# A change to a kernel

A Trainium2 kernel in Tile. Each change is traced through the code before it is run; then its result is given, and at the end why.

## The inputs

From the reference program:

~~~python
D_MODEL = 1024
BATCH = 1
SEQ = 512
DEPTH = 2
DEC_BATCH = 8
DEC_SEQ = 8
PAST_LEN = 2048
PAGE_SIZE = 128
N_EVEN = (DEPTH + 1) // 2
N_ODD = DEPTH // 2
CONV_A_DIM = D_MODEL // 2
CONV_A_WIDTH = 31
HEAD_DIM = 64
N_Q_HEADS = (D_MODEL // 2) // HEAD_DIM
N_KV_HEADS = N_Q_HEADS // 4
WINDOW = 128
ROPE_DIM = HEAD_DIM // 4
ROPE_THETA = 500000.0
IN_EVEN = 2 * CONV_A_DIM + (N_Q_HEADS + 2 * N_KV_HEADS) * HEAD_DIM
OUT_EVEN_IN = CONV_A_DIM + N_Q_HEADS * HEAD_DIM
D_INNER = 2 * D_MODEL
SSM_HEAD_DIM = 64
SSM_HEADS = D_INNER // SSM_HEAD_DIM
SSM_STATE = 128
SSM_GROUPS = 4
SSM_CONV_WIDTH = 4
SSM_CONV_DIM = D_INNER + 2 * SSM_GROUPS * SSM_STATE
IN_ODD = D_INNER + SSM_CONV_DIM + SSM_HEADS
SSD_CHUNK = 128
D_FF = ((8 * D_MODEL // 3 + 255) // 256) * 256
FFN_CONV_WIDTH = 3
EPS = 1e-6
kernel_name = "hybrid_conformer_swa_mamba2_convffn_step"
~~~

The reference program's inputs, by name, type and shape:

~~~text
x_prompt: float32 [1, 512, 1024]
x_sample: float32 [8, 8, 1024]
state_conv_a: float32 [1, 8, 30, 512]
cache_win_k: float32 [1, 8, 128, 2, 64]
cache_win_v: float32 [1, 8, 128, 2, 64]
state_conv_c: float32 [1, 8, 3, 3072]
state_ssm: float32 [1, 8, 32, 64, 128]
state_ffn_conv: float32 [2, 8, 2, 2816]
norm_mix_e: float32 [1, 1024]
w_in_e: float32 [1, 1024, 1792]
conv_a_w: float32 [1, 31, 512]
conv_a_b: float32 [1, 512]
ln_a_g: float32 [1, 512]
ln_a_b: float32 [1, 512]
q_norm_g: float32 [1, 64]
k_norm_g: float32 [1, 64]
sinks: float32 [1, 8]
w_out_e: float32 [1, 1024, 1024]
norm_mix_o: float32 [1, 1024]
w_in_o: float32 [1, 1024, 5152]
conv_c_w: float32 [1, 4, 3072]
conv_c_b: float32 [1, 3072]
dt_bias: float32 [1, 32]
a_log: float32 [1, 32]
d_skip: float32 [1, 32]
gnorm_c: float32 [1, 2048]
w_out_o: float32 [1, 2048, 1024]
norm_ffn: float32 [2, 1024]
w_gate: float32 [2, 1024, 2816]
w_up: float32 [2, 1024, 2816]
ffn_conv_w: float32 [2, 3, 2816]
ffn_conv_b: float32 [2, 2816]
w_down: float32 [2, 2816, 1024]
~~~

## The kernel

This version passes the check below. Parts that the changes do not touch are left out, as marked.

~~~python
import numpy as np
import concourse.bass as bass
import concourse.tile as tile
from concourse import mybir
F32 = mybir.dt.float32
F32R = mybir.dt.float32r
AF = mybir.ActivationFunctionType
ALU = mybir.AluOpType
ADD, SUB, MUL, MAX, MIN = ALU.add, ALU.subtract, ALU.mult, ALU.max, ALU.min
P = 128
NP = 512
T = 576
HB = 288
DM = 1024
NF = 22
EPS = 1e-6
NEG = -1.0e30
HALF = (slice(0, HB), slice(HB, T))
PARTS = ((0, 8), (8, 15), (15, 22))
PV, _n = {}, 0
for _name, _w in (
    ("norm_e", 8), ("norm_o", 8), ("norm_f0", 8), ("norm_f1", 8),
    ("ca_w", 4 * 31), ("ca_b", 4), ("ln_g", 4), ("ln_b", 4), ("q_g", 1), ("k_g", 1),
    ("fw0", NF * 3), ("fb0", NF), ("fw1", NF * 3), ("fb1", NF),
    ("cc_w", 24 * 4), ("cc_b", 24), ("dsk", 16), ("gn", 16),
    ("sink_p", 8), ("sink_s", 2), ("dtb", 32), ("alog", 32),
):
    PV[_name] = _n
    _n += _w
NPV = _n
CV, _n = {}, 0
for _name, _w in (
    ("ident", 128), ("prot", 128), ("blk64", 128), ("blk2", 2), ("tri", 128), ("amask", 256),
    ("smask", 2 * 192), ("tris", 64), ("bmat", 64), ("bsel", 8), ("selx", 256), ("selm", 128),
):
    CV[_name] = _n
    _n += _w
NCV = _n
class Builder:
    NSLOT = 56
    def __init__(self, nc, tc, d, stack):
        self.nc, self.tc, self.d = nc, tc, d
        self.const = stack.enter_context(tc.tile_pool(name="const", bufs=1))
        self.xp = stack.enter_context(tc.tile_pool(name="xp", bufs=1))
        self.wp = stack.enter_context(tc.tile_pool(name="wp", bufs=1))
        self.sp = stack.enter_context(tc.tile_pool(name="sp", bufs=1))
        self.mp = stack.enter_context(tc.tile_pool(name="mp", bufs=1))
        self.pp = stack.enter_context(tc.tile_pool(name="pp", bufs=1, space=bass.MemoryType.PSUM))
        self.dp = stack.enter_context(tc.tile_pool(name="dp", bufs=1, space=bass.MemoryType.DRAM))
        self.idle = list(range(self.NSLOT))
        self.used = {}
    def S(self, name, n=T, dt=F32, rows=P):
        i = self.idle.pop(0)
        t = self.sp.tile([rows, n], dt, tag=f"s{i}", bufs=1, name=name)
        self.used[id(t)] = (i, t)
        return t
    def free(self, *tiles):
        for t in tiles:
            if isinstance(t, (list, tuple)):
                self.free(*t)
            else:
                self.idle.append(self.used.pop(id(t))[0])
    def Z(self, name, n, rows=P, bufs=2):
        return self.mp.tile([rows, n], F32, tag=name, bufs=bufs, name=name)
    def ps(self, name="ps"):
        return self.pp.tile([P, 512], F32, tag="aux", bufs=4, name=name)
    def pm(self):
        return self.pp.tile([P, 512], F32, tag="mm", bufs=4, name="mm")
    def pv(self, name, i=0, n=1):
        o = PV[name] + i
        return self.par[:, o:o + n]
    def cv(self, name, i=0, n=None, rows=P):
        o = CV[name] + i
        return self.cst[0:rows, o:o + n]
    def setup(self):
        nc, d = self.nc, self.d
        self.par = self.const.tile([P, NPV], F32, name="par")
        nc.scalar.dma_start(self.par, d["par"])
        self.x = []
        for k in range(8):
            t = self.xp.tile([P, T], F32, tag=f"x{k}", bufs=1, name=f"x{k}")
            (nc.scalar if k % 2 else nc.sync).dma_start(t, d["x"][k])
            self.x.append(t)
        self.cst = self.const.tile([P, NCV], F32, name="cst")
        nc.scalar.dma_start(self.cst, d["cst"])
        self.o1024 = self.const.tile([P, P], F32, name="o1024")
        nc.gpsimd.memset(self.o1024, 1.0 / DM)
        self.o512 = self.const.tile([P, P], F32, name="o512")
        nc.gpsimd.memset(self.o512, 1.0 / 512)
        self.ones = self.const.tile([P, P], F32, name="ones")
        nc.gpsimd.memset(self.ones, 1.0)
        self.eps = self.const.tile([P, 1], F32, name="eps")
        nc.gpsimd.memset(self.eps, EPS)
        self.ident = self.cv("ident", 0, 128)
    def weights(self, src, n):
        nc = self.nc
        raw = self.wp.tile([P, 1024], F32, tag="wr", bufs=3, name="wr")
        nc.sync.dma_start(raw[:, :n], src)
        hi = self.wp.tile([P, 1024], F32R, tag="wh", bufs=3, name="wh")
        lo = self.wp.tile([P, 1024], F32R, tag="wl", bufs=3, name="wl")
        nc.scalar.activation(hi[:, :n], raw[:, :n], AF.Copy)
        nc.vector.tensor_tensor(lo[:, :n], raw[:, :n], hi[:, :n].bitcast(F32), op=SUB)
        return hi, lo
    def mm3(self, out, w, blocks, xs, sl, m=P):
        nc = self.nc
        hi, lo = w
        n = len(blocks)
        for i, (b, (xh, xl)) in enumerate(zip(blocks, xs)):
            ws = slice(b * m, (b + 1) * m)
            nc.tensor.matmul(out, hi[:, ws], xh[:, sl], start=i == 0, stop=False)
            nc.tensor.matmul(out, hi[:, ws], xl[:, sl], start=False, stop=False)
            nc.tensor.matmul(out, lo[:, ws], xh[:, sl], start=False, stop=i == n - 1)
    def pair(self, name):
        return self.S(name + "h", T, F32R), self.S(name + "l", T, F32R)
    def split(self, src, out, sl=slice(0, T)):
        nc = self.nc
        h, l = out
        nc.scalar.activation(h[:, sl], src, AF.Copy)
        nc.vector.tensor_tensor(l[:, sl], src, h[:, sl].bitcast(F32), op=SUB)
    def rstd(self, out, mean_ps, sl):
        nc = self.nc
        nc.scalar.activation(out[:, sl], mean_ps, AF.Sqrt, bias=self.eps)
        nc.vector.reciprocal(out[:, sl], out[:, sl])
    def sq_add(self, acc, src, first, sl):
        nc = self.nc
        if first:
            nc.scalar.activation(acc[:, sl], src, AF.Square)
        else:
            t = self.S("sq")
            nc.scalar.activation(t[:, sl], src, AF.Square)
            nc.vector.tensor_tensor(acc[:, sl], acc[:, sl], t[:, sl], op=ADD)
            self.free(t)
    def norm_begin(self, gname, early):
        self.gname, self.early = gname, early
        self.ssq, self.rs = self.S("ssq"), self.S("rs")
        self.h = [self.pair("h") for _ in range(8)]
    def norm_tile(self, m, sl):
        nc = self.nc
        x = self.x[m][:, sl]
        if self.early:
            g = self.pv(self.gname, m)
            h, l = self.h[m]
            nc.scalar.activation(h[:, sl], x, AF.Copy, scale=g)
            nc.vector.scalar_tensor_tensor(l[:, sl], x, g, h[:, sl].bitcast(F32), op0=MUL, op1=SUB)
        self.sq_add(self.ssq, x, m == 0, sl)
    def norm_half(self, half):
        nc = self.nc
        sl = HALF[half]
        pm = self.ps("pm")
        nc.tensor.matmul(pm[:, :HB], self.o1024, self.ssq[:, sl], start=True, stop=True)
        self.rstd(self.rs, pm[:, :HB], sl)
        if not self.early:
            for k in range(8):
                t = self.S("hf")
                nc.vector.scalar_tensor_tensor(t[:, sl], self.x[k][:, sl], self.pv(self.gname, k), self.rs[:, sl],
                                               op0=MUL, op1=MUL)
                self.split(t[:, sl], self.h[k], sl)
                self.free(t)
        if half == 1:
            self.free(self.ssq)
    def norm_end(self):
        self.free(self.rs, self.h)
    def units(self, todo, lead):
        for u0 in (0,) + tuple(range(lead, len(todo))):
            grp = todo[:lead] if u0 == 0 else todo[u0:u0 + 1]
            ws = [self.weights(src, 8 * m) for src, m, _ in grp]
            for half in (0, 1):
                for w, (src, m, evac) in zip(ws, grp):
                    p = self.pm()
                    self.mm3(p[:m, :HB], w, range(8), self.h, HALF[half], m)
                    evac(half, p)
    def add_x(self, m, half, p):
        nc = self.nc
        sl = HALF[half]
        nc.vector.tensor_tensor(self.x[m][:, sl], self.x[m][:, sl], p[:, :HB], op=ADD)
    def out_proj(self, srcs, xs, kper, norm=False, last_y=False):
        mper = 8 // len(srcs)
        ws = {}
        tail = (3 if mper == 1 else 4) if norm else 0
        order = [(m, hf) for m in range(8 - tail) for hf in (0, 1)]
        order += [(m, hf) for hf in (0, 1) for m in range(8 - tail, 8)]
        for m, hf in order:
            c = m // mper
            if c not in ws:
                ws[c] = self.weights(srcs[c], mper * kper * P)
            p = self.pm()
            self.mm3(p[:, :HB], ws[c], [(m % mper) * kper + k for k in range(kper)], xs, HALF[hf])
            self.add_x(m, hf, p)
            if norm:
                self.norm_tile(m, HALF[hf])
                if m == 7:
                    self.norm_half(hf)
            if last_y and hf == 1:
                self.nc.sync.dma_start(self.d["y"][m], self.x[m])
    def ffn(self, l, next_norm):
# ... lines 196 to 198 left out
        po = self.Z("fpo", NF * 2, bufs=1)
        sl_of, y_of = {}, {}
        gbuf = {}
        rs = self.rs
        bt = lambda ap: ap.rearrange("p (b t) -> p b t", t=8)
        def gate_evac(f):
            def go(half, p):
                if half == 0:
                    g = gbuf[f] = self.S("gbuf", 594)
                    gs = g[:, 514:594].rearrange("p (b c) -> p b c", c=10)
                    nc.gpsimd.memset(g[:, 0:2], 0.0)
                    nc.gpsimd.tensor_copy(gs[:, :, 0:2], hist[:, f * 16:f * 16 + 16].rearrange("p (b c) -> p b c", c=2))
                    nc.vector.tensor_tensor(g[:, 2:290], p[:, :HB], rs[:, :HB], op=MUL)
                    return
                g = gbuf.pop(f)
                gs = g[:, 514:594].rearrange("p (b c) -> p b c", c=10)
                nc.vector.tensor_tensor(g[:, 290:514], p[:, 0:224], rs[:, HB:NP], op=MUL)
                nc.vector.tensor_tensor(gs[:, :, 2:10], bt(p[:, 224:288]), bt(rs[:, NP:]), op=MUL)
                nc.gpsimd.tensor_copy(so[:, f * 16:f * 16 + 16].rearrange("p (b c) -> p b c", c=2), gs[:, :, 8:10])
                nc.gpsimd.tensor_copy(po[:, f * 2:f * 2 + 2], g[:, 512:514])
                cv = self.S("gconv", 594)
                w = lambda k: self.pv(f"fw{l}", f * 3 + k)
                nc.vector.tensor_scalar(cv[:, :592], g[:, 0:592], w(0), None, op0=MUL)
                for k in (1, 2):
                    nc.vector.scalar_tensor_tensor(cv[:, :592], g[:, k:592 + k], w(k), cv[:, :592], op0=MUL, op1=ADD)
                sl = sl_of[f] = self.S("gsilu")
                b = self.pv(f"fb{l}", f)
                nc.scalar.activation(sl[:, :NP], cv[:, :NP], AF.Silu, bias=b)
                nc.scalar.activation(bt(sl[:, NP:]), cv[:, 514:594].rearrange("p (b c) -> p b c", c=10)[:, :, 0:8],
                                     AF.Silu, bias=b)
                nc.vector.tensor_tensor(sl, sl, rs, op=MUL)
                self.free(g, cv)
            return go
        def up_evac(f):
            def go(half, p):
                sl = sl_of[f]
                nc.vector.tensor_tensor(sl[:, HALF[half]], p[:, :HB], sl[:, HALF[half]], op=MUL)
                if half == 1:
                    y_of[f] = self.pair("y")
                    self.split(sl, y_of[f])
                    self.free(sl_of.pop(f))
            return go
        G = lambda f: (d["w_gate"][l, f], P, gate_evac(f))
        U = lambda f: (d["w_up"][l, f], P, up_evac(f))
        lead = 3
        self.units([G(f) for f in range(lead)], lead)
        for a, b in PARTS:
            for f in range(a, b):
                self.units([U(f)] + ([G(f + lead)] if f + lead < NF else []), 1)
            last = b == NF
            if last:
                nc.sync.dma_start(d["ffn_s"][l], so)
                nc.sync.dma_start(d["ffn_p"][l], po)
                self.free(so, hist)
                self.norm_end()
                if next_norm:
                    self.norm_begin(*next_norm)
            self.out_proj([d["w_down"][l, m][:, a * P:b * P] for m in range(8)], [y_of[f] for f in range(a, b)],
                          b - a, last and next_norm is not None, last and next_norm is None)
            self.free([y_of.pop(f) for f in range(a, b)])
    def mix0(self):
        nc, d = self.nc, self.d
        self.norm_begin("norm_e", True)
        for k in range(8):
            self.norm_tile(k, slice(0, T))
        for half in (0, 1):
            self.norm_half(half)
        rs = self.rs
        cos, sin = self.S("cos"), self.S("sin")
        cas = [self.S("cas", 608) for _ in range(2)]
        cas_v = [cas[i // 2][:, (i % 2) * 304:(i % 2) * 304 + 304].rearrange("p (b c) -> p b c", c=38) for i in range(4)]
        for i in range(4):
            nc.gpsimd.dma_start(cas_v[i][:, :, 0:30], d["ca_hist"][i])
        nc.scalar.dma_start(cos, d["cos"])
        nc.scalar.dma_start(sin, d["sin"])
        cap = [self.S("cap", 542) for _ in range(4)]
        ca = [self.S("ca") for _ in range(4)]
        sg = {}
        bt = lambda ap: ap.rearrange("p (b t) -> p b t", t=8)
        def a_gate(i):
            def go(half, p):
                if half == 0:
                    sg[i] = self.S("sg")
                    nc.gpsimd.memset(cap[i][:, 0:30], 0.0)
                sl = HALF[half]
                s = sg[i][:, sl]
                nc.vector.tensor_tensor(s, p[:, :HB], rs[:, sl], op=MUL)
                nc.scalar.activation(s, s, AF.Sigmoid)
                nc.vector.tensor_tensor(s, s, rs[:, sl], op=MUL)
            return go
        def a_val(i):
            def go(half, p):
                s = sg[i]
                if half == 0:
                    nc.vector.tensor_tensor(cap[i][:, 30:318], p[:, :HB], s[:, :HB], op=MUL)
                else:
                    nc.vector.tensor_tensor(cap[i][:, 318:542], p[:, :224], s[:, HB:NP], op=MUL)
                    nc.vector.tensor_tensor(cas_v[i][:, :, 30:38], bt(p[:, 224:288]), bt(s[:, NP:]), op=MUL)
                    nc.gpsimd.dma_start(d["ca_p"][i], cap[i][:, 512:542])
                    nc.gpsimd.dma_start(d["ca_s"][i], cas_v[i][:, :, 8:38])
                    self.free(sg.pop(i))
            return go
        pq, pk = (self.Z(n_, P, bufs=1) for n_ in ("pq", "pk"))
        nc.vector.tensor_scalar(pq, self.cv("prot", 0, P), self.pv("q_g"), None, op0=MUL)
        nc.vector.tensor_scalar(pk, self.cv("prot", 0, P), self.pv("k_g"), None, op0=MUL)
        def rope(src, g, prot, dst_p, dst_s):
            t2 = self.S("rt2")
            nc.vector.scalar_tensor_tensor(t2, src, g, cos, op0=MUL, op1=MUL)
            t1 = self.S("rt1")
            for half in (0, 1):
                pr = self.ps("pr")
                nc.tensor.matmul(pr[:, :HB], prot, src[:, HALF[half]], start=True, stop=True)
                nc.vector.tensor_tensor(t1[:, HALF[half]], pr[:, :HB], sin[:, HALF[half]], op=MUL)
            nc.vector.tensor_tensor(dst_p, t2[:, :NP], t1[:, :NP], op=ADD)
            nc.vector.tensor_tensor(dst_s, bt(t2[:, NP:]), bt(t1[:, NP:]), op=ADD)
            self.free(t2, t1)
        rsq = self.Z("rsq", 36, bufs=1)
        qg = {}
        qf = [self.S("qf", NP) for _ in range(4)]
        qss = self.S("qss", NP)
        qs, sqs = qss[:, 0:256], qss[:, 256:512]
        qs_v, sqs_v = (a.rearrange("p (b j t) -> p b j t", j=4, t=8) for a in (qs, sqs))
        def q_evac(j):
            def go(half, p):
                if half == 0:
                    qg[j] = self.S("qg")
                sl = HALF[half]
                nc.vector.tensor_tensor(qg[j][:, sl], p[:, :HB], rs[:, sl], op=MUL)
                if half == 0:
                    return
                qsq = self.S("qsq", NP)
                nc.scalar.activation(qsq, qg[j][:, :NP], AF.Square)
                nc.scalar.activation(sqs_v[:, :, j, :], bt(qg[j][:, NP:]), AF.Square)
                rq = self.ps("rq")
                for c in range(4):
                    nc.tensor.matmul(rq[:, 2 * c:2 * c + 2], qsq[:, c * P:(c + 1) * P], self.cv("blk2", 0, 2),
                                     start=True, stop=True)
                rv = rsq[:, 0:32].rearrange("p (c k j) -> p c k j", k=2, j=4)
                nc.vector.tensor_copy(rv[:, :, :, j], rq[:, 0:8].rearrange("p (c k) -> p c k", k=2))
                rope(qg[j], self.pv("q_g"), pq, qf[j], qs_v[:, :, j, :])
                self.free(qg.pop(j), qsq)
            return go
        kf, vf = self.S("kf"), self.S("vf")
        kg, ksq, krs = self.S("kg"), self.S("ksq"), self.S("krs")
        def k_evac(half, p):
            sl = HALF[half]
            nc.vector.tensor_tensor(kg[:, sl], p[:, :HB], rs[:, sl], op=MUL)
            nc.scalar.activation(ksq[:, sl], kg[:, sl], AF.Square)
            pm = self.ps("pm")
            nc.tensor.matmul(pm[:, :HB], self.cv("blk64", 0, P), ksq[:, sl], start=True, stop=True)
            self.rstd(krs, pm[:, :HB], sl)
            if half == 1:
                rope(kg, self.pv("k_g"), pk, kf[:, :NP], bt(kf[:, NP:]))
                nc.vector.tensor_tensor(kf, kf, krs, op=MUL)
                nc.gpsimd.dma_start(d["wk_p"], kf[:, NP - P:NP])
                nc.gpsimd.dma_start(d["wk_s"], kf[:, NP:])
        vt, vts = self.S("vt", NP), self.Z("vts", P, bufs=1)
        def v_evac(half, p):
            sl = HALF[half]
            nc.vector.tensor_tensor(vf[:, sl], p[:, :HB], rs[:, sl], op=MUL)
            if half == 1:
                nc.gpsimd.dma_start(d["wv_p"], vf[:, NP - P:NP])
                nc.gpsimd.dma_start(d["wv_s"], vf[:, NP:])
                pt = self.ps("pt")
                for c in range(4):
                    nc.tensor.transpose(pt[:, c * P:(c + 1) * P], vf[:, c * P:(c + 1) * P], self.ident)
                nc.scalar.activation(vt, pt, AF.Copy)
                pt = self.ps("pt")
                nc.tensor.transpose(pt[0:64, 0:P], vf[:, NP:], self.ident)
                nc.scalar.activation(vts[0:64, :], pt[0:64, 0:P], AF.Copy)
        todo = []
        for i in range(4):
            todo += [(d["w_in_e"][4 + i], P, a_gate(i)), (d["w_in_e"][i], P, a_val(i))]
        todo += [(d["w_in_e"][12], P, k_evac), (d["w_in_e"][13], P, v_evac)]
        todo += [(d["w_in_e"][8 + j], P, q_evac(j)) for j in range(4)]
        self.units(todo, 2)
        self.free(kg, ksq, krs, vf, cos, sin)
        self.norm_end()
        rq = self.ps("rq")
        for bh in range(2):
            nc.tensor.matmul(rq[:, 2 * bh:2 * bh + 2], sqs[:, bh * P:(bh + 1) * P], self.cv("blk2", 0, 2),
                             start=True, stop=True)
        nc.vector.tensor_copy(rsq[:, 32:36], rq[:, 0:4])
        nc.scalar.activation(rsq, rsq, AF.Sqrt, bias=self.eps)
        nc.vector.reciprocal(rsq, rsq)
        nc.vector.tensor_scalar(rsq, rsq, 0.125, None, op0=MUL)
        nsink = self.Z("nsink", 10, bufs=1)
        nc.vector.tensor_scalar(nsink[:, 0:8], self.pv("sink_p", 0, 8), -1.0, None, op0=MUL)
        nc.vector.tensor_scalar(nsink[:, 8:10], self.pv("sink_s", 0, 2), -1.0, None, op0=MUL)
        oh = [self.pair("o") for _ in range(4)]
        def softmax(scores, masks, scl, sinks, nsinks, width):
            n = len(scores)
            mx, den = self.Z("mx", 4, bufs=4), self.Z("den", 4, bufs=4)
            neg, es = self.Z("neg", 4, bufs=4), self.Z("es", 4, bufs=4)
            sm = []
            for i, s in enumerate(scores):
                t = self.S("sm", width)
                nc.vector.tensor_tensor_reduce(t, s, masks, 1.0, -3.0e38, op0=ADD, op1=MAX, accum_out=mx[:, i:i + 1])
                sm.append(t)
            nc.vector.scalar_tensor_tensor(neg[:, :n], mx[:, :n], -1.0, scl, op0=MUL, op1=MUL)
            nc.vector.tensor_tensor(neg[:, :n], neg[:, :n], nsinks, op=MIN)
            nc.vector.tensor_tensor(es[:, :n], neg[:, :n], sinks, op=ADD)
            nc.scalar.activation(es[:, :n], es[:, :n], AF.Exp)
            for i, t in enumerate(sm):
                nc.scalar.activation(t, t, AF.Exp, bias=neg[:, i:i + 1], scale=scl[:, i:i + 1], accum_out=den[:, i:i + 1])
            nc.vector.tensor_tensor(den[:, :n], den[:, :n], es[:, :n], op=ADD)
            nc.vector.reciprocal(den[:, :n], den[:, :n])
            for i, t in enumerate(sm):
                nc.scalar.activation(t, t, AF.Copy, scale=den[:, i:i + 1])
            return sm
        for n in range(4):
            po = self.ps("po")
            for kv in range(2):
                rows = slice(kv * 64, kv * 64 + 64)
                k0 = max(n - 1, 0) * P
                width = (n + 1) * P - k0
                scores = []
                for j in range(4):
                    if j % 2 == 0:
                        p = self.ps("sc")
                    o = p[:, (j % 2) * width:(j % 2 + 1) * width]
                    nc.tensor.matmul(o, qf[j][rows, n * P:(n + 1) * P], kf[rows, k0:k0 + width], start=True, stop=True)
                    scores.append(o)
                c0 = n * 8 + kv * 4
                pr = softmax(scores, self.cv("amask", 256 - width, width), rsq[:, c0:c0 + 4],
                             self.pv("sink_p", kv * 4, 4), nsink[:, kv * 4:kv * 4 + 4], width)
                nch = width // P
                for c in range(nch):
                    pt = self.ps("pt")
                    for j in range(4):
                        nc.tensor.transpose(pt[:, j * P:(j + 1) * P], pr[j][:, c * P:(c + 1) * P], self.ident)
                    ptb = self.S("ptb", NP)
                    nc.scalar.activation(ptb, pt, AF.Copy)
                    ch = k0 // P + c
                    nc.tensor.matmul(po[rows, :], vt[:, ch * P + kv * 64:ch * P + kv * 64 + 64], ptb,
                                     start=c == 0, stop=c == nch - 1)
                    self.free(ptb)
                self.free(pr)
            for j in range(4):
                self.split(po[:, j * P:(j + 1) * P], oh[j], slice(n * P, (n + 1) * P))
        kct = [self.S("kct", 512) for _ in range(2)]
        vc = [self.S("vc", 512) for _ in range(2)]
        for i in range(2):
            nc.sync.dma_start(kct[i], d["kct"][i])
            nc.sync.dma_start(vc[i], d["vc"][i])
        po = self.ps("po")
        for bh in range(2):
            for kv in range(2):
                rows = slice(kv * 64, kv * 64 + 64)
                p = self.ps("sc")
                for b4 in range(4):
                    b = bh * 4 + b4
                    nc.tensor.matmul(p[b4 * 32:b4 * 32 + 32, 0:P], qs[rows, b * 32:b * 32 + 32],
                                     kct[bh][rows, b4 * P:(b4 + 1) * P], start=True, stop=True)
                nc.tensor.matmul(p[:, P:192], qs[rows, bh * P:(bh + 1) * P], kf[rows, NP:], start=True, stop=True)
                c0 = 32 + bh * 2 + kv
                pr, = softmax([p[:, 0:192]], self.cv("smask", bh * 192, 192), rsq[:, c0:c0 + 1],
                              self.pv("sink_s", kv), nsink[:, 8 + kv:9 + kv], 192)
                pt = self.ps("pt")
                nc.tensor.transpose(pt[:, 0:P], pr[:, 0:P], self.ident)
                nc.tensor.transpose(pt[0:64, P:2 * P], pr[:, P:192], self.ident)
                ptb = self.S("ptb", NP)
                nc.scalar.activation(ptb[:, 0:P], pt[:, 0:P], AF.Copy)
                nc.scalar.activation(ptb[0:64, P:2 * P], pt[0:64, P:2 * P], AF.Copy)
                o = po[rows, bh * P:(bh + 1) * P]
                nc.tensor.matmul(o, vts[0:64, kv * 64:kv * 64 + 64], ptb[0:64, P:2 * P], start=True, stop=False)
                for b4 in range(4):
                    nc.tensor.matmul(o[:, b4 * 32:b4 * 32 + 32],
                                     vc[bh][:, b4 * P + kv * 64:b4 * P + kv * 64 + 64],
                                     ptb[:, b4 * 32:b4 * 32 + 32], start=False, stop=b4 == 3)
                self.free(pr, ptb)
        po_v = po[:, 0:256].rearrange("p (b j t) -> p b j t", j=4, t=8)
        for j in range(4):
            h, l = oh[j]
            nc.scalar.activation(bt(h[:, NP:]), po_v[:, :, j, :], AF.Copy)
            nc.vector.tensor_tensor(bt(l[:, NP:]), po_v[:, :, j, :], bt(h[:, NP:].bitcast(F32)), op=SUB)
        self.out_proj([d["w_out_e"][1, c] for c in range(4)], oh, 4)
        self.free(oh, kct, vc, qf, qss, kf, vt)
        for i in range(4):
            a = ca[i]
            for k in range(31):
                w = self.pv("ca_w", i * 31 + k)
                for o, s in ((a[:, :NP], cap[i][:, k:k + NP]), (bt(a[:, NP:]), cas_v[i][:, :, k:k + 8])):
                    if k == 0:
                        nc.vector.tensor_scalar(o, s, w, self.pv("ca_b", i), op0=MUL, op1=ADD)
                    else:
                        nc.vector.scalar_tensor_tensor(o, s, w, o, op0=MUL, op1=ADD)
        lrs = self.S("lrs")
        cc = [self.pair("c") for _ in range(4)]
        for half in (0, 1):
            sl = HALF[half]
            pm = self.ps("pm")
            for i in range(4):
                nc.tensor.matmul(pm[:, :HB], self.o512, ca[i][:, sl], start=i == 0, stop=i == 3)
            for i in range(4):
                nc.vector.tensor_tensor(ca[i][:, sl], ca[i][:, sl], pm[:, :HB], op=SUB)
            pm = self.ps("pm")
            for i in range(4):
                t = self.S("sq", HB)
                nc.scalar.activation(t, ca[i][:, sl], AF.Square)
                nc.tensor.matmul(pm[:, :HB], self.o512, t, start=i == 0, stop=i == 3)
                self.free(t)
            self.rstd(lrs, pm[:, :HB], sl)
            for i in range(4):
                nc.vector.scalar_tensor_tensor(ca[i][:, sl], ca[i][:, sl], self.pv("ln_g", i), lrs[:, sl], op0=MUL, op1=MUL)
                nc.scalar.activation(ca[i][:, sl], ca[i][:, sl], AF.Silu, bias=self.pv("ln_b", i))
                self.split(ca[i][:, sl], cc[i], sl)
        self.norm_begin("norm_f0", True)
        self.out_proj([d["w_out_e"][0, c] for c in range(4)], cc, 4, True)
        self.free(cc, ca, cap, cas, lrs)
        nc.gpsimd.dma_start(d["wk_old"], d["kc_nat"])
        nc.gpsimd.dma_start(d["wv_old"], d["vc_nat"])
    def mix1(self):
        nc, d = self.nc, self.d
        hist, so = self.S("chist"), self.S("cso")
        nc.sync.dma_start(hist, d["cc_hist"])
        po = self.Z("cpo", 72, bufs=1)
        cbuf = {}
        bt = lambda ap: ap.rearrange("p (b t) -> p b t", t=8)
        def conv_evac(i, dst):
            def go(half, p):
                w = lambda k: self.pv("cc_w", i * 4 + k)
                if half == 0:
                    g, cv = cbuf[i] = self.S("cbuf", 603), self.S("cconv", 603)
                    gs = g[:, 515:603].rearrange("p (b c) -> p b c", c=11)
                    nc.gpsimd.memset(g[:, 0:3], 0.0)
                    nc.gpsimd.tensor_copy(gs[:, :, 0:3], hist[:, i * 24:i * 24 + 24].rearrange("p (b c) -> p b c", c=3))
                    nc.scalar.activation(g[:, 3:291], p[:, :HB], AF.Copy)
                    return
                g, cv = cbuf.pop(i)
                gs = g[:, 515:603].rearrange("p (b c) -> p b c", c=11)
                nc.scalar.activation(g[:, 291:515], p[:, 0:224], AF.Copy)
                nc.scalar.activation(gs[:, :, 3:11], bt(p[:, 224:288]), AF.Copy)
                nc.gpsimd.tensor_copy(so[:, i * 24:i * 24 + 24].rearrange("p (b c) -> p b c", c=3), gs[:, :, 8:11])
                nc.gpsimd.tensor_copy(po[:, i * 3:i * 3 + 3], g[:, 512:515])
                nc.scalar.activation(cv[:, :600], g[:, 0:600], AF.Copy, scale=w(0))
                for k in (1, 2, 3):
                    nc.vector.scalar_tensor_tensor(cv[:, :600], g[:, k:600 + k], w(k), cv[:, :600], op0=MUL, op1=ADD)
                b = self.pv("cc_b", i)
                nc.scalar.activation(dst[:, :NP], cv[:, :NP], AF.Silu, bias=b)
                nc.scalar.activation(bt(dst[:, NP:T]), cv[:, 515:603].rearrange("p (b c) -> p b c", c=11)[:, :, 0:8],
                                     AF.Silu, bias=b)
                self.free(g, cv)
            return go
        dtr = self.S("dtr", T, rows=32)
        def dt_evac(half, p):
            nc.scalar.activation(dtr[:, HALF[half]], p[0:32, :HB], AF.Copy)
        bfm, cfm, xss = {}, {}, {}
        def bc_units(g):
            bfm[g], cfm[g] = self.S("bfm"), self.S("cfm", 608)
            nc.gpsimd.memset(cfm[g][:, T:608], 0.0)
            return [(d["w_in_o"][32 + g], P, conv_evac(16 + g, bfm[g])),
                    (d["w_in_o"][36 + g], P, conv_evac(20 + g, cfm[g]))]
        def x_units(g):
            xss[g] = [self.S("xs") for _ in range(4)]
            return [(d["w_in_o"][16 + 4 * g + t], P, conv_evac(4 * g + t, xss[g][t])) for t in range(4)]
        self.units([(d["w_dt"], 32, dt_evac)] + bc_units(0), 3)
        W = 160
        pt = self.ps("pt")
# ... lines 558 to 563 left out
        bias = self.pv("dtb", 0, 32)
# ... lines 565 to 616 left out
        pt = self.ps("pt")
# ... lines 618 to 620 left out
        pt = self.ps("pt")
        nc.tensor.transpose(pt[0:32, 0:64], ac[0:64, 128:160], self.ident[0:64, 0:64])
        nc.scalar.activation(acr[:, NP:], pt[0:32, 0:64], AF.Copy)
        acd = self.dp.tile([32, T], F32, name="acd")
# ... lines 625 to 628 left out
        for g in range(4):
            bf, cf, xs = bfm.pop(g), cfm.pop(g), xss.pop(g)
            hs = lambda c: slice(c * 32 + 8 * g, c * 32 + 8 * g + 8)
            pt = self.ps("pt")
# ... lines 633 to 636 left out
            pt = self.ps("pt")
# ... lines 638 to 655 left out
                pt = self.ps("pt")
# ... lines 657 to 661 left out
            H = []
# ... lines 663 to 709 left out
            for t in range(4):
# ... lines 711 to 733 left out
                for bh in range(2):
                    nc.tensor.matmul(ysp[:, t * 64:t * 64 + 64], yo[bh][:, t * P:(t + 1) * P], self.cv("selm", bh * 64, 64),
                                     start=False, stop=bh == 1)
                y = xs[t]
                dk = self.pv("dsk", 4 * g + t)
                nc.vector.scalar_tensor_tensor(y[:, :NP], y[:, :NP], dk, yp, op0=MUL, op1=ADD)
                nc.vector.scalar_tensor_tensor(y[:, NP:], y[:, NP:], dk, ysp[:, t * 64:t * 64 + 64], op0=MUL, op1=ADD)
            self.free(bf, cf, cbm, xdt, H, es, yo)
            yv = xs
            ssq, rs = self.S("gssq"), self.S("grs")
            def z_evac(t):
                def go(half, p):
                    sl = HALF[half]
                    zs = self.S("zs", HB)
                    nc.scalar.activation(zs, p[:, :HB], AF.Silu)
                    nc.vector.tensor_tensor(yv[t][:, sl], yv[t][:, sl], zs, op=MUL)
                    self.sq_add(ssq, yv[t][:, sl], t == 0, sl)
                    self.free(zs)
                return go
            self.units([(d["w_in_o"][4 * g + t], P, z_evac(t)) for t in range(4)], 1)
            ys = [self.pair("y") for _ in range(4)]
            for half in (0, 1):
                sl = HALF[half]
                pm = self.ps("pm")
                nc.tensor.matmul(pm[:, :HB], self.o512, ssq[:, sl], start=True, stop=True)
                self.rstd(rs, pm[:, :HB], sl)
                for t in range(4):
                    nc.vector.scalar_tensor_tensor(yv[t][:, sl], yv[t][:, sl], self.pv("gn", 4 * g + t), rs[:, sl], op0=MUL, op1=MUL)
                    self.split(yv[t][:, sl], ys[t], sl)
            self.free(ssq, rs, xs)
            if g < 3:
                self.units(bc_units(g + 1), 1)
                self.units(x_units(g + 1), 1)
            else:
                nc.sync.dma_start(d["cc_s"], so)
                nc.sync.dma_start(d["cc_p"], po)
                self.free(so, hist)
                self.norm_end()
                self.norm_begin("norm_f1", True)
            self.out_proj([d["w_out_o"][g, c] for c in range(4)], ys, 4, g == 3)
            self.free(ys)
def build(nc, tc, d):
    from contextlib import ExitStack
    with ExitStack() as stack:
        b = Builder(nc, tc, d, stack)
        b.setup()
        b.mix0()
        b.ffn(0, ("norm_o", False))
        b.mix1()
        b.ffn(1, None)
def constants():
    f = np.float32
    c = np.zeros((P, NCV), f)
    def put(name, a, i=0):
        c[:a.shape[0], CV[name] + i:CV[name] + i + a.shape[1]] = a
    put("ident", np.eye(P, dtype=f))
    prot = np.zeros((P, P), f)
    for o in (0, 64):
# ... lines 792 to 795 left out
    half = np.arange(P) // 64
    put("blk64", (half[:, None] == half[None, :]).astype(f) / f(64))
    put("blk2", (half[:, None] == np.arange(2)[None, :]).astype(f) / f(64))
    s, l = np.arange(P)[:, None], np.arange(P)[None, :]
    put("tri", (s <= l).astype(f))
# ... lines 801 to 817 left out
    pos = np.concatenate([np.arange(NP), np.tile(2048 + np.arange(8), 8)]).astype(f)
# ... lines 819 to 825 left out
def kernel(**inputs):
    import concourse.bacc as bacc
    from concourse.bass_utils import run_bass_kernel_spmd
    I = {k: np.asarray(v) for k, v in inputs.items()}
    cc = np.ascontiguousarray
    def chan(a):
        c = a.shape[-1]
        a = a.reshape(-1, c // P, P)
        return a.transpose(2, 1, 0).reshape(P, -1)
    def pack(w):
        k, m = w.shape
        return cc(w.reshape(k // P, P, m // P, P).transpose(2, 1, 0, 3).reshape(m // P, P, k))
    def pack_out(w, groups):
        return cc(w.reshape(groups, 4, P, 4, 2, P).transpose(0, 3, 2, 4, 1, 5).reshape(groups, 4, P, 1024))
    perm = np.concatenate([np.r_[j * 64:j * 64 + 64, (j + 4) * 64:(j + 4) * 64 + 64] for j in range(4)])
    x = np.concatenate([I["x_prompt"].reshape(NP, DM), I["x_sample"].reshape(64, DM)])
    par = np.concatenate([
        chan(I["norm_mix_e"]), chan(I["norm_mix_o"]), chan(I["norm_ffn"][0]), chan(I["norm_ffn"][1]),
        chan(I["conv_a_w"][0]), chan(I["conv_a_b"]), chan(I["ln_a_g"]), chan(I["ln_a_b"]),
        np.tile(I["q_norm_g"][0], 2)[:, None], np.tile(I["k_norm_g"][0], 2)[:, None],
# ... lines 846 to 848 left out
        np.tile(np.repeat(I["sinks"][0].reshape(2, 4), 8, axis=1), (1, 4)).T,
        np.broadcast_to(I["dt_bias"][0][None, :], (P, 32)), np.broadcast_to(I["a_log"][0][None, :], (P, 32)),
    ], axis=1)
    cst, cos, sin = constants()
    w_in_e = I["w_in_e"][0]
    w_in_e = np.concatenate([w_in_e[:, :1024], w_in_e[:, 1024:1536][:, perm], w_in_e[:, 1536:]], axis=1)
# ... lines 855 to 884 left out
    for name, a in ins.items():
        a = arrays["in_" + name] = cc(a)
        d[name] = nc.dram_tensor("in_" + name, a.shape, mybir.dt.from_np(a.dtype), kind="ExternalInput").ap()
    for name, shape in outs.items():
        d[name] = nc.dram_tensor("out_" + name, shape, F32, kind="ExternalOutput").ap()
# ... lines 890 to 894 left out
    win = lambda old, new: np.concatenate(
        [o[old].reshape(8, 120, 2, 64), o[new].reshape(2, 64, 8, 8).transpose(2, 3, 0, 1)], axis=1)[None]
# ... lines 897 to 910 left out
~~~

## The check

Each version is built for the chip and then run in the instruction-level simulator with its race detector on. The run must end, and the outputs must be finite and agree with the reference within bounds. A version can fail by a data race, a semaphore race, a deadlock, NaN or inf, wrong values, a read of memory that it has not written, or a refusal by the build. The simulator fills memory that was never written with NaN and refuses most reads of bytes that still belong to an earlier tile. Tile gives a tile its slot at its first write; tiles of one tag take their slots in the order in which the code first writes them, while other ready work may be reordered; a deadlock over slots is found when the kernel is built. The race detector takes semaphore waits and drains, with what follows from them, as order. Queue order serves between TensorE's matmuls and transposes, except in the row-tile case below; on another engine it does not order a compute instruction's write after an earlier compute instruction's read, whatever the distance. It also counts as data races, when nothing orders them, two engines on one PSUM bank and 32-partition quadrant, reads included; two matmuls from different row tiles of one tiling mode into one bank and quadrant; and two Pool instructions in which different Q7 cores both read or both write the same 16 partitions, the cores being counted from each operand's start partition. A wait on an engine's compute instruction covers its earlier compute instructions. Most reads of SBUF or PSUM bytes last written under another tensor's name are refused, padding included.

## Change 1, to the kernel above

~~~diff
--- before.py
+++ after.py
@@ -37,7 +37,8 @@
     _n += _w
 NCV = _n
 class Builder:
-    NSLOT = 56
+    NSLOT = 47
+    EXTRA = 9
     def __init__(self, nc, tc, d, stack):
         self.nc, self.tc, self.d = nc, tc, d
         self.const = stack.enter_context(tc.tile_pool(name="const", bufs=1))
@@ -51,7 +52,8 @@
         self.used = {}
     def S(self, name, n=T, dt=F32, rows=P):
         i = self.idle.pop(0)
-        t = self.sp.tile([rows, n], dt, tag=f"s{i}", bufs=1, name=name)
+        pool = self.sp if i < self.NSLOT else self.ep
+        t = pool.tile([rows, n], dt, tag=f"s{i}", bufs=1, name=name)
         self.used[id(t)] = (i, t)
         return t
     def free(self, *tiles):
@@ -81,17 +83,18 @@
             t = self.xp.tile([P, T], F32, tag=f"x{k}", bufs=1, name=f"x{k}")
             (nc.scalar if k % 2 else nc.sync).dma_start(t, d["x"][k])
             self.x.append(t)
-        self.cst = self.const.tile([P, NCV], F32, name="cst")
-        nc.scalar.dma_start(self.cst, d["cst"])
-        self.o1024 = self.const.tile([P, P], F32, name="o1024")
+        self.eps = self.const.tile([P, 1], F32, name="eps")
+        nc.gpsimd.memset(self.eps, EPS)
+        self.o1024 = self.const.tile([P, 1], F32, name="o1024")
         nc.gpsimd.memset(self.o1024, 1.0 / DM)
         self.o512 = self.const.tile([P, P], F32, name="o512")
         nc.gpsimd.memset(self.o512, 1.0 / 512)
         self.ones = self.const.tile([P, P], F32, name="ones")
         nc.gpsimd.memset(self.ones, 1.0)
-        self.eps = self.const.tile([P, 1], F32, name="eps")
-        nc.gpsimd.memset(self.eps, EPS)
+        self.cst = self.const.tile([P, NCV], F32, name="cst")
         self.ident = self.cv("ident", 0, 128)
+    def setup_consts(self):
+        self.nc.scalar.dma_start(self.cst, self.d["cst"])
     def weights(self, src, n):
         nc = self.nc
         raw = self.wp.tile([P, 1024], F32, tag="wr", bufs=3, name="wr")
@@ -117,10 +120,29 @@
         h, l = out
         nc.scalar.activation(h[:, sl], src, AF.Copy)
         nc.vector.tensor_tensor(l[:, sl], src, h[:, sl].bitcast(F32), op=SUB)
-    def rstd(self, out, mean_ps, sl):
+    def rstd(self, out, accs, col, sl):
         nc = self.nc
-        nc.scalar.activation(out[:, sl], mean_ps, AF.Sqrt, bias=self.eps)
-        nc.vector.reciprocal(out[:, sl], out[:, sl])
+        w = col.shape[-1]
+        c96 = lambda c: slice(sl.start + 96 * c, sl.start + 96 * c + 96)
+        pt = self.ps("pt")
+        for c in range(3):
+            for i, a in enumerate(accs):
+                nc.tensor.matmul(pt[0:96, c * w:c * w + w], a[:, c96(c)], col, start=i == 0, stop=i == len(accs) - 1)
+        r = self.Z("rs_r", 6, bufs=2)[0:96, 0:3 * w]
+        nc.scalar.activation(r, pt[0:96, 0:3 * w], AF.Sqrt, bias=self.eps[0:96])
+        nc.vector.reciprocal(r, r)
+        pr = self.ps("pr")
+        for k in range(w):
+            dg = self.S("dg")
+            nc.vector.tensor_tensor(dg[0:96, :HB].rearrange("p (c t) -> p c t", t=96),
+                                    self.ident[0:96, 0:96].unsqueeze(1).broadcast_to([96, 3, 96]),
+                                    r[:, k::w].unsqueeze(2).broadcast_to([96, 3, 96]), op=MUL)
+            if w == 1:
+                nc.tensor.matmul(pr[:, :HB], self.ones[0:96, :], dg[0:96, :HB], start=True, stop=True)
+            else:
+                nc.tensor.matmul(pr[k * 64:k * 64 + 64, :HB], self.ones[0:96, 0:64], dg[0:96, :HB], start=True, stop=True)
+            self.free(dg)
+        nc.scalar.activation(out[:, sl], pr[:, :HB], AF.Copy)
     def sq_add(self, acc, src, first, sl):
         nc = self.nc
         if first:
@@ -146,9 +168,7 @@
     def norm_half(self, half):
         nc = self.nc
         sl = HALF[half]
-        pm = self.ps("pm")
-        nc.tensor.matmul(pm[:, :HB], self.o1024, self.ssq[:, sl], start=True, stop=True)
-        self.rstd(self.rs, pm[:, :HB], sl)
+        self.rstd(self.rs, [self.ssq], self.o1024, sl)
         if not self.early:
             for k in range(8):
                 t = self.S("hf")
@@ -264,6 +284,7 @@
         for half in (0, 1):
             self.norm_half(half)
         rs = self.rs
+        self.setup_consts()
         cos, sin = self.S("cos"), self.S("sin")
         cas = [self.S("cas", 608) for _ in range(2)]
         cas_v = [cas[i // 2][:, (i % 2) * 304:(i % 2) * 304 + 304].rearrange("p (b c) -> p b c", c=38) for i in range(4)]
@@ -271,14 +292,15 @@
             nc.gpsimd.dma_start(cas_v[i][:, :, 0:30], d["ca_hist"][i])
         nc.scalar.dma_start(cos, d["cos"])
         nc.scalar.dma_start(sin, d["sin"])
-        cap = [self.S("cap", 542) for _ in range(4)]
-        ca = [self.S("ca") for _ in range(4)]
+        cap = []
+        ca = [self.S("ca") for _ in range(2)]
         sg = {}
         bt = lambda ap: ap.rearrange("p (b t) -> p b t", t=8)
         def a_gate(i):
             def go(half, p):
                 if half == 0:
                     sg[i] = self.S("sg")
+                    cap.append(self.S("cap", 542))
                     nc.gpsimd.memset(cap[i][:, 0:30], 0.0)
                 sl = HALF[half]
                 s = sg[i][:, sl]
@@ -344,9 +366,7 @@
             sl = HALF[half]
             nc.vector.tensor_tensor(kg[:, sl], p[:, :HB], rs[:, sl], op=MUL)
             nc.scalar.activation(ksq[:, sl], kg[:, sl], AF.Square)
-            pm = self.ps("pm")
-            nc.tensor.matmul(pm[:, :HB], self.cv("blk64", 0, P), ksq[:, sl], start=True, stop=True)
-            self.rstd(krs, pm[:, :HB], sl)
+            self.rstd(krs, [ksq], self.cv("blk2", 0, 2), sl)
             if half == 1:
                 rope(kg, self.pv("k_g"), pk, kf[:, :NP], bt(kf[:, NP:]))
                 nc.vector.tensor_tensor(kf, kf, krs, op=MUL)
@@ -366,14 +386,11 @@
                 pt = self.ps("pt")
                 nc.tensor.transpose(pt[0:64, 0:P], vf[:, NP:], self.ident)
                 nc.scalar.activation(vts[0:64, :], pt[0:64, 0:P], AF.Copy)
-        todo = []
-        for i in range(4):
-            todo += [(d["w_in_e"][4 + i], P, a_gate(i)), (d["w_in_e"][i], P, a_val(i))]
-        todo += [(d["w_in_e"][12], P, k_evac), (d["w_in_e"][13], P, v_evac)]
-        todo += [(d["w_in_e"][8 + j], P, q_evac(j)) for j in range(4)]
-        self.units(todo, 2)
+        pair = lambda i: [(d["w_in_e"][4 + i], P, a_gate(i)), (d["w_in_e"][i], P, a_val(i))]
+        qkv = [(d["w_in_e"][12], P, k_evac), (d["w_in_e"][13], P, v_evac)]
+        qkv += [(d["w_in_e"][8 + j], P, q_evac(j)) for j in range(4)]
+        self.units(pair(0) + pair(1) + qkv, 2)
         self.free(kg, ksq, krs, vf, cos, sin)
-        self.norm_end()
         rq = self.ps("rq")
         for bh in range(2):
             nc.tensor.matmul(rq[:, 2 * bh:2 * bh + 2], sqs[:, bh * P:(bh + 1) * P], self.cv("blk2", 0, 2),
@@ -406,36 +423,51 @@
             for i, t in enumerate(sm):
                 nc.scalar.activation(t, t, AF.Copy, scale=den[:, i:i + 1])
             return sm
-        for n in range(4):
-            po = self.ps("po")
-            for kv in range(2):
-                rows = slice(kv * 64, kv * 64 + 64)
-                k0 = max(n - 1, 0) * P
-                width = (n + 1) * P - k0
-                scores = []
+        pos = {}
+        def scores(n, kv):
+            rows = slice(kv * 64, kv * 64 + 64)
+            k0 = max(n - 1, 0) * P
+            width = (n + 1) * P - k0
+            sc = []
+            for j in range(4):
+                if j % 2 == 0:
+                    p = self.ps("sc")
+                o = p[:, (j % 2) * width:(j % 2 + 1) * width]
+                nc.tensor.matmul(o, qf[j][rows, n * P:(n + 1) * P], kf[rows, k0:k0 + width], start=True, stop=True)
+                sc.append(o)
+            c0 = n * 8 + kv * 4
+            return softmax(sc, self.cv("amask", 256 - width, width), rsq[:, c0:c0 + 4],
+                           self.pv("sink_p", kv * 4, 4), nsink[:, kv * 4:kv * 4 + 4], width)
+        def values(n, kv, pr):
+            rows = slice(kv * 64, kv * 64 + 64)
+            if kv == 0:
+                pos[n] = self.ps("po")
+            po = pos[n]
+            k0 = max(n - 1, 0)
+            nch = n + 1 - k0
+            for c in range(nch):
+                pt = self.ps("pt")
                 for j in range(4):
-                    if j % 2 == 0:
-                        p = self.ps("sc")
-                    o = p[:, (j % 2) * width:(j % 2 + 1) * width]
-                    nc.tensor.matmul(o, qf[j][rows, n * P:(n + 1) * P], kf[rows, k0:k0 + width], start=True, stop=True)
-                    scores.append(o)
-                c0 = n * 8 + kv * 4
-                pr = softmax(scores, self.cv("amask", 256 - width, width), rsq[:, c0:c0 + 4],
-                             self.pv("sink_p", kv * 4, 4), nsink[:, kv * 4:kv * 4 + 4], width)
-                nch = width // P
-                for c in range(nch):
-                    pt = self.ps("pt")
-                    for j in range(4):
-                        nc.tensor.transpose(pt[:, j * P:(j + 1) * P], pr[j][:, c * P:(c + 1) * P], self.ident)
-                    ptb = self.S("ptb", NP)
-                    nc.scalar.activation(ptb, pt, AF.Copy)
-                    ch = k0 // P + c
-                    nc.tensor.matmul(po[rows, :], vt[:, ch * P + kv * 64:ch * P + kv * 64 + 64], ptb,
-                                     start=c == 0, stop=c == nch - 1)
-                    self.free(ptb)
-                self.free(pr)
-            for j in range(4):
-                self.split(po[:, j * P:(j + 1) * P], oh[j], slice(n * P, (n + 1) * P))
+                    nc.tensor.transpose(pt[:, j * P:(j + 1) * P], pr[j][:, c * P:(c + 1) * P], self.ident)
+                ptb = self.S("ptb", NP)
+                nc.scalar.activation(ptb, pt, AF.Copy)
+                ch = k0 + c
+                nc.tensor.matmul(po[rows, :], vt[:, ch * P + kv * 64:ch * P + kv * 64 + 64], ptb,
+                                 start=c == 0, stop=c == nch - 1)
+                self.free(ptb)
+            self.free(pr)
+            if kv == 1:
+                for j in range(4):
+                    self.split(po[:, j * P:(j + 1) * P], oh[j], slice(n * P, (n + 1) * P))
+        todo = [(n, kv) for n in range(4) for kv in range(2)]
+        ready = []
+        for it in todo:
+            ready.append((it, scores(*it)))
+            if len(ready) > 1:
+                (n, kv), pr = ready.pop(0)
+                values(n, kv, pr)
+        (n, kv), pr = ready.pop(0)
+        values(n, kv, pr)
         kct = [self.S("kct", 512) for _ in range(2)]
         vc = [self.S("vc", 512) for _ in range(2)]
         for i in range(2):
@@ -472,18 +504,28 @@
             h, l = oh[j]
             nc.scalar.activation(bt(h[:, NP:]), po_v[:, :, j, :], AF.Copy)
             nc.vector.tensor_tensor(bt(l[:, NP:]), po_v[:, :, j, :], bt(h[:, NP:].bitcast(F32)), op=SUB)
+        self.units(pair(2) + pair(3), 1)
+        self.norm_end()
         self.out_proj([d["w_out_e"][1, c] for c in range(4)], oh, 4)
         self.free(oh, kct, vc, qf, qss, kf, vt)
         for i in range(4):
-            a = ca[i]
+            seg = self.segp.tile([P, 72 * 38], F32, tag="seg", bufs=2, name="seg")
+            sv = seg.rearrange("p (g c) -> p g c", c=38)
+            src = cap[i][:, 0:38].copy()
+            win = bass.AP(tensor=src.tensor, offset=src.offset, ap=[list(src.ap[0]), [8, 64], [1, 38]])
+            nc.scalar.activation(sv[:, 0:64, :], win, AF.Copy)
+            nc.scalar.activation(sv[:, 64:72, :], cas_v[i], AF.Copy)
+            if i > 1:
+                ca.append(self.S("ca"))
+            a = bt(ca[i])
             for k in range(31):
                 w = self.pv("ca_w", i * 31 + k)
-                for o, s in ((a[:, :NP], cap[i][:, k:k + NP]), (bt(a[:, NP:]), cas_v[i][:, :, k:k + 8])):
-                    if k == 0:
-                        nc.vector.tensor_scalar(o, s, w, self.pv("ca_b", i), op0=MUL, op1=ADD)
-                    else:
-                        nc.vector.scalar_tensor_tensor(o, s, w, o, op0=MUL, op1=ADD)
+                if k == 0:
+                    nc.vector.tensor_scalar(a, sv[:, :, 0:8], w, self.pv("ca_b", i), op0=MUL, op1=ADD)
+                else:
+                    nc.vector.scalar_tensor_tensor(a, sv[:, :, k:k + 8], w, a, op0=MUL, op1=ADD)
         lrs = self.S("lrs")
+        csq = [self.S("csq") for _ in range(4)]
         cc = [self.pair("c") for _ in range(4)]
         for half in (0, 1):
             sl = HALF[half]
@@ -492,20 +534,16 @@
                 nc.tensor.matmul(pm[:, :HB], self.o512, ca[i][:, sl], start=i == 0, stop=i == 3)
             for i in range(4):
                 nc.vector.tensor_tensor(ca[i][:, sl], ca[i][:, sl], pm[:, :HB], op=SUB)
-            pm = self.ps("pm")
             for i in range(4):
-                t = self.S("sq", HB)
-                nc.scalar.activation(t, ca[i][:, sl], AF.Square)
-                nc.tensor.matmul(pm[:, :HB], self.o512, t, start=i == 0, stop=i == 3)
-                self.free(t)
-            self.rstd(lrs, pm[:, :HB], sl)
+                nc.scalar.activation(csq[i][:, sl], ca[i][:, sl], AF.Square)
+            self.rstd(lrs, csq, self.o512[:, 0:1], sl)
             for i in range(4):
                 nc.vector.scalar_tensor_tensor(ca[i][:, sl], ca[i][:, sl], self.pv("ln_g", i), lrs[:, sl], op0=MUL, op1=MUL)
                 nc.scalar.activation(ca[i][:, sl], ca[i][:, sl], AF.Silu, bias=self.pv("ln_b", i))
                 self.split(ca[i][:, sl], cc[i], sl)
         self.norm_begin("norm_f0", True)
         self.out_proj([d["w_out_e"][0, c] for c in range(4)], cc, 4, True)
-        self.free(cc, ca, cap, cas, lrs)
+        self.free(cc, ca, cap, cas, lrs, csq)
         nc.gpsimd.dma_start(d["wk_old"], d["kc_nat"])
         nc.gpsimd.dma_start(d["wv_old"], d["vc_nat"])
     def mix1(self):
@@ -754,9 +792,7 @@
             ys = [self.pair("y") for _ in range(4)]
             for half in (0, 1):
                 sl = HALF[half]
-                pm = self.ps("pm")
-                nc.tensor.matmul(pm[:, :HB], self.o512, ssq[:, sl], start=True, stop=True)
-                self.rstd(rs, pm[:, :HB], sl)
+                self.rstd(rs, [ssq], self.o512[:, 0:1], sl)
                 for t in range(4):
                     nc.vector.scalar_tensor_tensor(yv[t][:, sl], yv[t][:, sl], self.pv("gn", 4 * g + t), rs[:, sl], op0=MUL, op1=MUL)
                     self.split(yv[t][:, sl], ys[t], sl)
@@ -777,7 +813,10 @@
     with ExitStack() as stack:
         b = Builder(nc, tc, d, stack)
         b.setup()
-        b.mix0()
+        with tc.tile_pool(name="segp", bufs=1) as b.segp:
+            b.mix0()
+        b.ep = stack.enter_context(tc.tile_pool(name="ep", bufs=1))
+        b.idle += range(b.NSLOT, b.NSLOT + b.EXTRA)
         b.ffn(0, ("norm_o", False))
         b.mix1()
         b.ffn(1, None)
~~~

### Trace

1. The diff, in its order.
   - `NSLOT` goes 56 to 47, with `EXTRA = 9`. `S` takes tiles with index 47 and up from `self.ep`.
   - `setup`: `eps` moves earlier, `o1024` shrinks to [P,1], the `cst` tile is still made, and its DMA moves to `setup_consts`.
   - `rstd` takes accumulators, a column and a slice. It uses two "aux" PSUM tiles, `rs_r` [96, 3w], one slot `dg` per k, `self.ident` and `self.ones`.
   - `norm_half` calls the new `rstd`.
   - `mix0` calls `setup_consts` after both norm halves. `cap` tiles are made in `a_gate`, and two of the `ca` tiles later.
   - `k_evac` uses `blk2` with w=2.
   - The units are split: pairs 0 and 1 with qkv first, pairs 2 and 3 after attention.
   - Attention is pipelined one item deep through `ready`.
   - The depthwise convolution reads `seg` [P,2736], bufs=2, which is filled through a hand-built window pattern.
   - Layer norm uses four `csq` tiles. The gated norm in `mix1` uses the new `rstd`.
   - `build` opens `segp` around `mix0`, then opens `ep` and extends `idle`.

2. Slots in `mix0`, limit 47. `ssq`, `rs` and 16 `h` tiles make 18, and `sq` makes 19. With `ssq` held, `dg` also makes 19. After the norm 17 remain. `cos`, `sin`: 19; `cas`: 21; `ca`: 23; `qf`, `qss`: 28; `kf`, `vf`: 30; `kg`, `ksq`, `krs`: 33; `vt`: 34. Two `cap` tiles: 36. In `q_evac`, `qg`, `qsq`, `rt2` and `rt1` peak at 40. Freeing six gives 30, and `oh` gives 38. Two score sets of four give 46, and `ptb` gives 47. That is exactly the limit, so `self.idle.pop(0)` finds an entry.

3. Later in `mix0`: 38 plus `kct` and `vc` is 42, and `pr` and `ptb` make 44. With pairs 2 and 3, two `cap` and one `sg` make 45. `norm_end` removes 17 and leaves 27. Freeing `oh`, `kct`, `vc`, `qf`, `qss`, `kf`, `vt` (19) leaves 8. Two `ca`, `lrs`, four `csq` and eight `cc` make 23. `norm_begin` makes 41, and one temporary makes 42. No empty list occurs.

4. Space: nine slots leave `mix0`. At 608 columns each is 2432 bytes, 21888 in all. `seg` takes 2 × 2736 × 4 = 21888 bytes. `ep` comes after `segp` closes. `o1024` shrinks and `rs_r` is a few bytes. Growth is small.

5. The seg window: `ap=[list(src.ap[0]), [8, 64], [1, 38]]` has a last element 63·8+37 = 541 in a 542-column tile. Dim 0 keeps the partition step. Groups 64 to 71 come from `cas_v[i]`, whose shape is [P,8,38]. Tap k=30 reads columns 30 to 37 of 38. The index of output token 8g+t is 8g+t+k in `cap`, the same element as before. This holds.

6. Attention PSUM: do four "aux" buffers suffice? First writes go sc, sc for (0,0); sc, sc for (0,1); then pt, po, sc, sc for (1,0); then pt for (0,1). `po` occupies one buffer until its splits after `values(0,1)`; the sc and pt tiles are read by `softmax` and `ptb` beforehand, so three buffers rotate. `po` of n=1 is first written after those splits in code order. No circular wait appears.

7. The arithmetic of the new `rstd`, w=1: each matmul has lhsT `a[:, c96(c)]` [128,96] and rhs `col` [128,1], giving the mean per token on 96 partitions. `dg` is [96,3,96], the identity times r broadcast along its last axis. `ones[0:96, :]` transposed times `dg` puts r[c,t] on every partition in column 96c+t. For w=2, `r[:, k::w]` picks columns k, k+2, k+4, and rows k·64 to k·64+63 receive head k. `blk2` holds 1/64, as `blk64` did. Both outputs are start=True, in separate quadrants. The values are right provided `self.ident` holds the identity. The 0.0 products need finite operands.

8. Who writes `self.ident` before the first read? `self.ident = self.cv("ident", 0, 128)` is a view of `self.cst`. In `setup`, `self.cst = self.const.tile([P, NCV], F32, name="cst")` is followed by no write. The only write in the printed lines is `self.nc.scalar.dma_start(self.cst, self.d["cst"])` in `setup_consts`.

9. Who calls it, and when? `build` runs `b.setup()` and then `b.mix0()`. `mix0` runs `norm_begin`, eight `norm_tile` calls, then `for half in (0, 1): self.norm_half(half)`, then `rs = self.rs`, and only then `self.setup_consts()`. No other printed call exists, and `setup` and this stretch of `mix0` are printed in full.

10. What does `norm_half(0)` issue? It calls `self.rstd(self.rs, [self.ssq], self.o1024, sl)`. With w=1 the loop runs once and issues VectorE `tensor_tensor` with input `self.ident[0:96, 0:96].unsqueeze(1).broadcast_to([96, 3, 96])`. This precedes the DMA in code order, and so does the same read in half 1.

11. Could the dependency tracking still put the DMA first? Dependencies follow the traced accesses in code order. The read has no earlier writer to depend on, while the DMA is a later write over the same bytes and must wait for both reads. The old `norm_half` read only `o1024`, `ssq` and `eps`, all written by memset or compute, which is why a late `cst` would have been harmless there; the new diagonal step is not. The read therefore meets 96 × 96 words of `cst` that nothing has written.

12. Which form would the failure take? The tile gets its slot at its first write, and here the first access is a read. Either the build rejects the read of a tile without a slot, or the simulator meets never-written memory, whose fill is NaN. The refused or flagged read comes ahead of any NaN reaching an output. A read of unwritten memory describes the fault itself.

13. Remaining places: `eps[0:96]` is written by memset. `rs_r` is written by the Sqrt before the reciprocal. `csq` is written whole per half. `cap[i]` is appended in order of i, and pair i's gate evacuation for half 0 precedes its value evacuation. In `mix1` the constants are loaded by then. None of these adds an earlier fault.

14. Weighing: slots, window, PSUM rotation and arithmetic close. The read of `self.ident` in `norm_half(0)` ahead of `setup_consts()` is certain on every schedule and is nearly the first work of the kernel. The forecast is a read of never-written memory, with a build-time rejection or deadlock as the less likely form.

Verdict before the run: it reads memory that it has not written, or goes out of bounds (chance of passing: 3 in 100).

### Result

The version read memory that it had not written, or went out of bounds.

~~~text
RuntimeError: Attempt to read data for sbuf tensor cst_101 (id: 19) accessed memory that's uninitialized
~~~

## Trying a fix

Steps 8 to 10 found this: `cst_101` in the message is the `cst` tile, read as `self.ident` by `rstd` inside `norm_half(0)` before `setup_consts` has loaded it. The load must precede both norm halves; it can still follow the eight `norm_tile` calls.

~~~diff
--- before.py
+++ after.py
@@ -282,8 +282,8 @@
         for k in range(8):
             self.norm_tile(k, slice(0, T))
+        self.setup_consts()
         for half in (0, 1):
             self.norm_half(half)
         rs = self.rs
-        self.setup_consts()
         cos, sin = self.S("cos"), self.S("sin")
         cas = [self.S("cas", 608) for _ in range(2)]
~~~

The DMA becomes the earlier writer of `cst`, so the diagonal step in each half waits for it, and every later constant read does too. No slot, space or PSUM buffer is added. The remaining risk is a second fault that the early stop hid: the hand-built `win` pattern, the two-head `rstd`, or the reordered attention. The arithmetic in steps 2 to 7 supports them, so a pass is likely. Chance of passing: 85 in 100.

The patched version passed the check.

The run confirms that with the load ahead of both norm halves the whole check passes, the window pattern and the reordered attention included; the patched version was not run on a chip. The patch cures the fault. It gives up only the late place of the load: the DMA of all of `cst` now stands before the norm halves in code order instead of after them, still outside `setup`.

## Why change 1 failed

The rule comes from the check: a version can fail by a read of memory that it has not written. Tile orders a read and a write of the same bytes as the code traces them, so a later DMA cannot supply an earlier read.

Before the change `setup` loaded `cst`, and `rstd` did not read the identity.

A chip would be harmed too (not run). `dg` would hold leftover bytes times r, and `self.ones[0:96, :]` sums them into `rs`, so nothing in the code makes the norm right.

The trace in hindsight. The forecast was right. Step 10 decided it, by placing the `self.ident[0:96, 0:96]` read inside `norm_half(0)`; steps 8, 9 and 11 had found the sole writer, placed it after both halves, and shown that tracking keeps it there. The slot counts recount to 47 at the attention peak and 45 in the late pairs, and the window ends at element 541 of 542; the pass of the patched version agrees with them. Step 12 left open whether the build would reject a tile whose first access is a read; the run settles that it came as an uninitialized read. Step 4 took 608 columns for each slot, the widest that the printed lines ask for rather than a proven width, and nothing rests on it. Step 11's list of what the old `norm_half` read leaves out the PSUM mean and `rs`, which it had itself written before reading them; with `early` false it also read `x` and `par`.

To carry over. When a change delays the load of a tile or adds reads of it, list every view of that tile and check that each read comes after a write of its bytes in code order.
